# Transformer stack with dilated, sink, and differential attention plus FFN branches

A Trainium2 kernel in raw Bass, and a series of changes to it. Each change is traced through the code, then its result is given.

The sync engine streams weight strips into three `raw` slots. The scalar engine copies each strip to a high part, the vector engine subtracts to get the low part, and the tensor engine multiplies; `loaded`, `hi_done`, `lo_done` and `used` pace the slots. A first layer runs 16 attention units and an MLP, then `Fori(0, LAYERS)` repeats a layer of FFN, attention and FFN. In each attention loop the vector engine runs `maxima` for unit i, `reciprocals` for unit i - 1 and `read_out` for unit i - 2, while the scalar engine does the exponentials. In the repeated layers each branch is added to `xres`, which the pool engine has scaled by ALPHA, and a layer norm split between the vector and pool engines follows. All order between engines comes from hand-placed semaphores, and order within an engine, the tensor engine's own matmuls and transposes apart, from explicit drains or from a chain of such semaphores through other engines.

## The inputs

The reference program's inputs, by name, type and shape:

~~~text
x: float32 [1, 256, 1024]
positions: int32 [1, 256]
ln1_g: float32 [1, 1024]
w_in: float32 [1, 1024, 5120]
q_norm_a: float32 [1, 64]
k_norm_a: float32 [1, 64]
q_norm_b: float32 [1, 64]
k_norm_b: float32 [1, 64]
sinks: float32 [1, 8]
w_branch_a: float32 [1, 256, 1024]
w_branch_b: float32 [1, 512, 1024]
w_out: float32 [1, 1024, 1024]
ln2_g: float32 [1, 1024]
w_up: float32 [1, 1024, 4096]
w_down: float32 [1, 4096, 1024]
positions_2: int32 [1, 256]
w_in_2: float32 [2, 1024, 2304]
w_out_2: float32 [2, 1024, 1024]
diff_lambda_2: float32 [2, 4, 64]
diff_subln_g_2: float32 [2, 128]
swa_sink_2: float32 [2, 8]
ffn1_w_in_2: float32 [2, 1024, 5632]
ffn1_w_out_2: float32 [2, 2816, 1024]
ffn2_w_in_2: float32 [2, 1024, 5632]
ffn2_w_out_2: float32 [2, 2816, 1024]
ln_g_2: float32 [2, 3, 1024]
ln_b_2: float32 [2, 3, 1024]
~~~

## The kernel

This version passes the check below. Parts that the changes do not touch are left out, as marked.

~~~python
import math
from contextlib import ExitStack
import numpy as np
import concourse.bass as bass
from concourse import mybir
P = 128
TOK = 256
TT = TOK // P
DM = 1024
KD = DM // P
HD = 64
N1 = 5120
DIL_W = 768
DIL_G, DIL_SLOTS = 3, 4
V1, QB1, KB1, VB1, QKV1 = 2 * DIL_W, 3 * DIL_W, 3 * DIL_W + 512, 3 * DIL_W + 640, 3 * DIL_W + 768
OA_W = DIL_SLOTS * HD
FF1 = 4 * DM
N2 = 2304
DK2, DV2, SQ2, SK2, SV2 = 512, 1024, 1536, 2048, 2176
FF2 = 2816
LAYERS = 2
KV = 2
ALPHA = (2.0 * LAYERS) ** 0.25
EPS1, EPS2 = 1e-6, 1e-5
LAMBDA_INIT = [0.8 - 0.6 * math.exp(-0.3 * l) for l in range(LAYERS)]
SCALE = HD ** -0.5
NEG = -1e30
ROPE1, ROPE2 = 8, 32
ROPES = ROPE1 + ROPE2
INV_FREQ = [float(v) for v in np.concatenate([
    np.float32(500000.0) ** (-np.arange(0, 16, 2, dtype=np.float32) / np.float32(16)),
    np.float32(10000.0) ** (-np.arange(0, 64, 2, dtype=np.float32) / np.float32(64))]).astype(np.float32)]
TWO_PI = (6.28125, 1.9350051879882812e-3, 3.0199159819567528e-7)
ROUND = 1.5 * 2.0 ** 23
PI_LOW = 3.1415925
SLOTS = 3
BW = 512
STRIP = (3, 3, 2)
# ... lines 39 to 41 left out
STEP_BLOCKS = (1, 1, 1, 1, 1, 1, 1, 1, 1, 1, 2, 2, 2, 2, 2, 2, 2, 0)
NORMS = ((24, 0), (24, 0), (10, QB1), (10, QB1))
MLP_S = FF1 // BW
FFN_H = BW // 2
FFN_S = FF2 // FFN_H
PROJ2 = ((0, BW), (DK2, BW), (SQ2, BW), (SK2, 2 * KV * HD), (DV2, BW))
S2 = len(PROJ2)
T_BRANCH = S1
T_WOUT1 = T_BRANCH + 1
T_MLP = T_WOUT1 + 2
T_LAYER = T_MLP + 2 * MLP_S
L_PROJ = FFN_S
L_WOUT = L_PROJ + S2
L_FFN2 = L_WOUT + 2
L_TRIPLES = L_FFN2 + FFN_S
UNITS = 16
# ... lines 58 to 64 left out
ALU = mybir.AluOpType
ACT = mybir.ActivationFunctionType
AX = mybir.AxisListType
def build(nc, x, positions, ln1_g, w_in, q_norm_a, k_norm_a, q_norm_b, k_norm_b, sinks, w_branch_a,
# ... lines 69 to 85 left out
    with ctx:
        def sb(name, shape, dt=F32):
            return ctx.enter_context(nc.sbuf_tensor(name, shape, dt))
        def sem(name):
            return ctx.enter_context(nc.semaphore(name))
# ... lines 91 to 105 left out
        ln_b = sb("ln_b", [P, DM])
        mask = sb("mask", [P, 6, TOK], BF16)
        ident = sb("ident", [P, P])
        dist = sb("dist", [P, P], I32)
# ... lines 110 to 112 left out
        pos_f = sb("pos_f", [P, 2, TT])
        inv = sb("inv", [P, ROPES])
        ang = sb("ang", [P, TT, ROPES])
        turns = sb("turns", [P, TT, ROPES])
        part = sb("part", [P, TT, ROPES])
        cosb = sb("cosb", [P, TT, ROPES])
        sinb = sb("sinb", [P, TT, ROPES])
        rope = sb("rope", [P, 4, 8 * ROPE2])
        half = sb("half", [P, 24])
        ssum = sb("ssum", [P, 24])
        rstd = sb("rstd", [P, 24])
        stats = sb("stats", [P, TT, 2, 6])
        mv = sb("mv", [P, TT, 2])
        lrs = sb("lrs", [P, TT])
        top = sb("top", [P, 4, 2])
        ntop = sb("ntop", [P, 4, 2])
        dsink = sb("dsink", [P, 4, 2])
        esink = sb("esink", [P, 4, 2])
        den = sb("den", [P, 4, 2])
        rden = sb("rden", [P, 4, 2])
        sink1 = sb("sink1", [P, 8])
        sink2 = sb("sink2", [P, LAYERS, 8])
        sinkc = sb("sinkc", [P, 8])
        dlam = sb("dlam", [P, LAYERS, 4, HD])
        dprod = sb("dprod", [P, LAYERS, 2, HD])
        dsum = sb("dsum", [P, LAYERS, 2])
        dexp = sb("dexp", [P, LAYERS, 2])
        lam = sb("lam", [P, LAYERS])
        lamc = sb("lamc", [P, 1])
# ... lines 142 to 151 left out
        ps = ctx.enter_context(nc.psum_tensor("ps", [P, 8, BW], F32))
        loaded = [sem(f"loaded{j}") for j in range(SLOTS)]
        hi_done = [sem(f"hi_done{j}") for j in range(SLOTS)]
        lo_done = [sem(f"lo_done{j}") for j in range(SLOTS)]
        used = [sem(f"used{j}") for j in range(SLOTS)]
        x_loaded = sem("x_loaded")
        const_loaded = sem("const_loaded")
        g_loaded = sem("g_loaded")
        ident_ready = sem("ident_ready")
        mask_pool = sem("mask_pool")
        mask_mod = sem("mask_mod")
        half_set = sem("half_set")
        consts_set = sem("consts_set")
        ang_ready = sem("ang_ready")
        trig_ready = sem("trig_ready")
        lam_sum = sem("lam_sum")
        lam_exp = sem("lam_exp")
        rms_sum = sem("rms_sum")
        rms_rstd = sem("rms_rstd")
        xt_src = sem("xt_src")
        xt_tr = sem("xt_tr")
        xt_hi_done = sem("xt_hi_done")
        xt_lo_done = sem("xt_lo_done")
# ... lines 175 to 204 left out
        def mlp_up(s):
            return T_MLP if isinstance(s, int) and s == 0 else T_MLP + 2 * s - 1
        def dil_unit(u):
            return u // TT, u % TT
        def pair_unit(u):
            return (u - UNITS // 2) // TT, u % TT
        def masked_rows(first, u):
            if first and u < UNITS // 2:
                w = (u % TT + 1) * P
                return [[(g * w, w, g) for g in range(DIL_G)]]
            w = (u % TT + 1) * P if first else TOK
            kind = 3 if first else 4 + u % TT
            return [[(r * w, w, kind)] for r in range(KV)]
        def mask_of(kind, w):
            return mask[:, kind, TOK - w:TOK]
        def load(sp, slot, t, dst, src, inc=32):
            if not isinstance(t, int) or t > 0:
                sp.wait_ge(lo_done[slot], t)
            if not isinstance(t, int):
                sp.nop()
            sp.dma_start(dst, src).then_inc(loaded[slot], inc)
        def load_strip(sp, t, w, col, width):
            k = 0
            for j, n in enumerate(STRIP):
                load(sp, j, t, raw[j][:, 0:n, 0:width], w[:, k:k + n, ds(col, width)])
                k += n
        def load_ffn_in(sp, t, w, l, s):
            for j in range(2):
                load(sp, j, t, raw[j][:, :, 0:FFN_H], w[l, :, 4 * j:4 * j + 4, ds(s * FFN_H, FFN_H)], 16)
                sp.dma_start(raw[j][:, :, FFN_H:BW],
                             w[l, :, 4 * j:4 * j + 4, ds(s * FFN_H + FF2, FFN_H)]).then_inc(loaded[j], 16)
        def load_ffn_out(sp, t, w, l, s):
            load(sp, 2, t, raw[2][:, :, :].rearrange("p (k h) n -> p k (h n)", h=2), w[l, s, :, :, :])
        def load_down(sp, t, s):
            k = 0
            for j, n in enumerate((2, 1, 1)):
                load(sp, j, t, raw[j][:, 0:2 * n, :].rearrange("p (k h) n -> p k (h n)", h=2),
                     w_down_r[s, :, k:k + n, :])
                k += n
        def load_ln(sp, l, j):
            n = XT1 * (l + 1) + (0, 1, 3)[j]
            sp.wait_ge(xt_src, 2 * n + 2)
            sp.dma_start(ln_g[:, :], ln_g_2[l, j, :].partition_broadcast(P)).then_inc(g_loaded, 16)
            sp.dma_start(ln_b[:, :], ln_b_2[l, j, :].partition_broadcast(P)).then_inc(g_loaded, 16)
        def load_ffn(sp, t, f, l):
            wi, wo = ffn_in_r[f], ffn_out_r[f]
            load_ffn_in(sp, t + 1, wi, l, 1)
            load_ffn_out(sp, t, wo, l, 0)
            load_ffn_in(sp, t + 2, wi, l, 2)
            load_ffn_out(sp, t + 1, wo, l, 1)
            load_ln(sp, l, 2 * f)
            with sp.Fori(3, FFN_S) as s:
                load_ffn_in(sp, t + s, wi, l, s)
                load_ffn_out(sp, t + s - 1, wo, l, s - 1)
        def load_strip2(sp, t, l, j, slots):
            col, width = PROJ2[j]
            for q in slots:
                k = sum(STRIP[:q])
                load(sp, q, t, raw[q][:, 0:STRIP[q], 0:width], w_in2_r[l, :, k:k + STRIP[q], col:col + width])
        block = ctx.enter_context(nc.Block())
        @block.sync
        def _(sp):
            for t in range(TT):
                sp.dma_start(xres[:, t, :], x_r[:, t, :]).then_inc(x_loaded, 16)
            sp.dma_start(ln_g[:, :], ln1_g[0, :].partition_broadcast(P)).then_inc(g_loaded, 16)
            load_strip(sp, 0, w_in_r, 0, BW)
            with sp.Fori(1, S1) as s:
                load_strip(sp, s, w_in_r, s * BW, BW)
            load(sp, 0, T_BRANCH, raw[0][:, :, :].rearrange("p (k h) n -> p k (h n)", h=2), wa_r[:, 0:2, :])
            for j in (1, 2):
                load(sp, j, T_BRANCH, raw[j][:, :, :].rearrange("p (k h) n -> p k (h n)", h=2),
                     wb_r[:, 2 * j - 2:2 * j, :])
            for s in range(2):
                load_strip(sp, T_WOUT1 + s, w_out_r, s * BW, BW)
            sp.wait_ge(xt_src, 2)
            sp.dma_start(ln_g[:, :], ln2_g[0, :].partition_broadcast(P)).then_inc(g_loaded, 16)
            load_strip(sp, T_MLP, w_up_r, 0, BW)
            with sp.Fori(1, MLP_S) as s:
                load_strip(sp, T_MLP - 1 + s * 2, w_up_r, s * BW, BW)
                load_down(sp, T_MLP + s * 2, s - 1)
            load_down(sp, T_LAYER - 1, MLP_S - 1)
            load_ffn_in(sp, T_LAYER, ffn_in_r[0], 0, 0)
            with sp.Fori(0, LAYERS) as l:
                t = T_LAYER + L_TRIPLES * l
                load_ffn(sp, t, 0, l)
                load_strip2(sp, t + L_PROJ, l, 0, (0, 1))
                load_ffn_out(sp, t + FFN_S - 1, ffn_out_r[0], l, FFN_S - 1)
                load_strip2(sp, t + L_PROJ, l, 0, (2,))
                for j in range(1, S2):
                    load_strip2(sp, t + L_PROJ + j, l, j, (0, 1, 2))
                load_ln(sp, l, 1)
                for s in range(2):
                    load_strip(sp, t + L_WOUT + s, w_out2_r[l], s * BW, BW)
                load_ffn_in(sp, t + L_FFN2, ffn_in_r[1], l, 0)
                load_ffn(sp, t + L_FFN2, 1, l)
                load_ffn_in(sp, t + L_TRIPLES, ffn_in_r[0], LAYERS - 1 - l, 0)
                load_ffn_out(sp, t + L_FFN2 + FFN_S - 1, ffn_out_r[1], l, FFN_S - 1)
            for t in range(TT):
                sp.wait_ge(xt_src, 2 * (XT1 + XT1 * LAYERS) + t + 1)
                sp.dma_start(out_r[:, t, :], xres[:, t, :]).then_inc(stored, 16)
            sp.wait_ge(stored, 16 * TT)
        def rsqrt(pool, dst, src, scale, eps, done):
            pool.nop()
            pool.tensor_scalar(dst, src, scale, eps, ALU.mult, ALU.add)
            pool.drain()
            pool.tensor_tensor(dst, dst, half[:, 0:dst.shape[-1]], ALU.pow).then_inc(done, 1)
        def scale_residual(pool, n, q):
            pool.wait_ge(xt_tr, 4 * n + 4)
            pool.nop()
            pool.tensor_scalar(xres[:, :, :], xres[:, :, :], ALPHA, 0.0, ALU.mult, ALU.add).then_inc(x_scaled, 1)
        def norm_pool(pool, q):
            for t in range(TT):
                pool.wait_ge(var_ready, 2 * q + t + 1)
                rsqrt(pool, lrs[:, t:t + 1], mv[:, t, 1:2], 1.0, EPS2, lrs_ready)
            for t in range(TT):
                pool.wait_ge(ln_scaled, 2 * q + t + 1)
                pool.tensor_tensor(xres[:, t, :], xres[:, t, :], ln_b[:, :], ALU.add).then_inc(xt_src, 1)
        def rms_pool(pool, i):
            for t in range(TT):
                pool.wait_ge(rms_sum, 2 * i + t + 1)
                rsqrt(pool, lrs[:, t:t + 1], mv[:, t, 1:2], 1.0 / DM, EPS1, rms_rstd)
        @block.gpsimd
        def _(pool):
            pool.memset(half[:, :], -0.5).then_inc(half_set, 1)
            pool.memset(ident[:, :], 0.0)
            pool.drain()
            pool.affine_select(out=ident[:, :], in_=ident[:, :], compare_op=ALU.not_equal, fill=1.0,
                               base=0, pattern=[[-1, P]], channel_multiplier=1).then_inc(ident_ready, 1)
            with nc.allow_non_contiguous_dma(reason="positions, one to a partition"):
                pool.dma_start(pos_i[:, 0, :], positions.rearrange("a (t p) -> p (a t)", p=P)).then_inc(const_loaded, 16)
                pool.dma_start(pos_i[:, 1, :], positions_2.rearrange("a (t p) -> p (a t)", p=P)).then_inc(const_loaded, 16)
            for j, g in enumerate((q_norm_a, k_norm_a, q_norm_b, k_norm_b)):
                pool.dma_start(gain[:, j, :], g[0, :].partition_broadcast(P)).then_inc(const_loaded, 16)
            pool.dma_start(sink1[:, :], sinks[0, :].partition_broadcast(P)).then_inc(const_loaded, 16)
            pool.dma_start(sink2[:, :, :], swa_sink_2.partition_broadcast(P)).then_inc(const_loaded, 16)
            pool.dma_start(subg[:, :, :], diff_subln_g_2.partition_broadcast(P)).then_inc(const_loaded, 16)
            pool.dma_start(dlam[:, :, :, :], diff_lambda_2.partition_broadcast(P)).then_inc(const_loaded, 16)
            rms_pool(pool, 0)
            for j, f in enumerate(INV_FREQ):
                pool.memset(inv[:, j:j + 1], f)
            pool.memset(mask[:, :, :], 0.0)
            pool.iota(dist[:, :], [[1, P]], base=P, channel_multiplier=-1).then_inc(consts_set, 1)
            pool.drain()
            pool.wait_ge(mask_mod, 1)
            for kind in range(5):
                pool.affine_select(out=mask[:, kind, P:TOK], in_=mask[:, kind, P:TOK], compare_op=ALU.is_ge,
                                   fill=NEG, base=0, pattern=[[-1, P]], channel_multiplier=1)
            for kind, least in ((0, 0), (5, 0), (3, 1)):
                pool.affine_select(out=mask[:, kind, 0:P], in_=mask[:, kind, 0:P], compare_op=ALU.is_ge,
                                   fill=NEG, base=-least, pattern=[[1, P]], channel_multiplier=-1)
            pool.drain().then_inc(mask_pool, 1)
            for i, (heads, _) in enumerate(NORMS):
                pool.wait_ge(head_ss, i + 1)
                rsqrt(pool, rstd[:, 0:heads], ssum[:, 0:heads], 1.0 / HD, EPS1, head_rstd)
            for s in range(S1_GATES, S1):
                pool.wait_ge(proj_out, 2 * s + 2)
                g = gates[:, :, (s - S1_GATES) * BW:(s - S1_GATES + 1) * BW]
                pool.tensor_scalar(g, g, 0.5, 0.5, ALU.mult, ALU.add).then_inc(gate_half, 1)
            rms_pool(pool, 1)
            with pool.Fori(0, LAYERS) as l:
                n, q = XT1 * (l + 1), 3 * l
                scale_residual(pool, n, q)
                norm_pool(pool, q)
                scale_residual(pool, n + 1, q + 1)
                pool.wait_ge(o_out, UNITS * (l + 1) + UNITS // 2)
                pool.tensor_tensor(square[:, 0:TT * BW].rearrange("p (t n) -> p t n", t=TT), heads_out[:, :, 0:BW],
                                   heads_out[:, :, 0:BW], ALU.mult).then_inc(dsq, 1)
                pool.wait_ge(dsum_ready, l + 1)
                rsqrt(pool, drs[:, :], dss[:, :], 1.0 / (2 * HD), EPS2, drs_ready)
                norm_pool(pool, q + 1)
                scale_residual(pool, n + 3, q + 2)
                norm_pool(pool, q + 2)
        def split_hi(act, slot, t, n, width=BW):
            act.wait_ge(loaded[slot], 32 * (t + 1))
            if not isinstance(t, int) or t > 0:
                act.wait_ge(used[slot], t)
            act.activation(whi[slot][:, 0:n, 0:width], raw[slot][:, 0:n, 0:width], ACT.Copy).then_inc(hi_done[slot], 1)
        def split_lo(dve, slot, t, n, width=BW):
            dve.wait_ge(hi_done[slot], t + 1)
            dve.tensor_tensor(wlo[slot][:, 0:n, 0:width], raw[slot][:, 0:n, 0:width],
                              whi[slot][:, 0:n, 0:width].bitcast(F32), ALU.subtract).then_inc(lo_done[slot], 1)
        def split_round(split, eng, t, width=BW, after=(3, 3), after_width=BW):
            split(eng, 2, t, STRIP[2], width)
            split(eng, 0, t + 1, after[0], after_width)
            split(eng, 1, t + 1, after[1], after_width)
        def gate_plan():
            blocks, at = [], 0
            for n in STEP_BLOCKS:
                blocks.append(range(at, at + n))
                at += n
            assert at == (S1 - S1_SOLID) * KD
            step_of = {b: i for i, r in enumerate(blocks) for b in r}
            ends = [step_of[s * KD + sum(STRIP[:j + 1]) - 1] for s in range(S1 - S1_SOLID) for j in range(SLOTS)]
            splits = {0: [(2, S1_SOLID, STRIP[2])]}
            for c in range(3, len(ends) + 3):
                s, j = S1_SOLID + c // 3, c % 3
                splits.setdefault(ends[c - 3] + 1, []).append((j, s, STRIP[j] if s < S1 else 4))
            reads = {ends[3 * s + 2] + 1: S1_SOLID + s for s in range(S1 - S1_SOLID)}
            return blocks, splits, reads
        def xt_act(act, n, tiles=KD):
            for t in range(TT):
                for b in range(2):
                    m = min(4, tiles - 4 * b)
                    act.wait_ge(xt_tr, 4 * n + 2 * t + b + 1)
                    act.activation(xt_hi[:, 4 * b:4 * b + m, t * P:(t + 1) * P],
                                   ps[:, 2 * t + b, 0:m * P].rearrange("p (k n) -> p k n", k=m),
                                   ACT.Copy).then_inc(xt_hi_done, 1)
        def paired(ap, heads):
            return ap.rearrange("p (g r d) -> p r g d", r=KV, d=HD)[:, heads // 4]
        def read_strip(act, done, parts, banks, func=ACT.Copy, scale=1.0):
            act.wait_ge(used[2], done)
            for t in range(TT):
                for col, width, dst in parts:
                    src, d = ps[:, banks[t], col:col + width], dst(t)
                    if len(d.shape) == 3:
                        src = src.rearrange("p (g d) -> p g d", d=HD)
                    m = act.activation(d, src, func, scale=scale)
                m.then_inc(proj_out, 1)
        def read_proj1(act, s):
# ... lines 424 to 432 left out
            read_strip(act, s + 1, parts, (2 * (s % 2), 2 * (s % 2) + 1))
        def read_gate(act, s):
            c = (s - S1_GATES) * BW
            read_strip(act, s + 1, [(0, BW, lambda t: gates[:, t, c:c + BW])], (0, 1), ACT.Tanh, 0.5)
# ... lines 437 to 450 left out
        def set_of(first, u):
            b = 2 + 2 * (u % 2) if first else 2 * (u % 3)
            return ps[:, b:b + 2, :].rearrange("p b n -> p (b n)")
        def width_of(first, u):
            if first and u < UNITS // 2:
                return DIL_G * P * (u % TT + 1)
            if first:
                return KV * P * (u % TT + 1)
            return TOK if u < UNITS // 2 else KV * TOK
        def exps(act, first, base, u):
# ... lines 461 to 475 left out
            for r in range(KV):
                act.activation(e[:, r * w:(r + 1) * w], e[:, r * w:(r + 1) * w], ACT.Exp,
                               bias=ntop[:, i, r:r + 1], accum_out=den[:, i, r:r + 1])
            act.activation(esink[:, i, :], dsink[:, i, :], ACT.Exp).then_inc(e_ready, 1)
        def read_pt(act, first, base, u):
            w = width_of(first, u)
            act.wait_ge(pt_ready, base + u + 1)
            if u >= 2:
                act.wait_ge(o_ready, base + u - 1)
            act.activation(ptb[u % 2][:, 0:w], set_of(first, u)[:, 0:w], ACT.Copy).then_inc(pt_out, 1)
        def head_square(act, i):
            heads, col = NORMS[i]
            if i > 0:
                act.wait_ge(head_ss, i)
            act.drain()
            act.activation(square[:, 0:heads * HD], proj[:, i % 2, col:col + heads * HD], ACT.Square).then_inc(head_sq, 1)
        def rms_act(act, i):
            for t in range(TT):
                act.activation(normed[:, t, :], xres[:, t, :], ACT.Square,
                               accum_out=mv[:, t, 1:2]).then_inc(rms_sum, 1)
        def hidden_act(act, g, done, par, ffn):
            act.wait_ge(used[1 if ffn else 2], done)
            w = FFN_H if ffn else BW
            for t in range(TT):
                o = act.activation(hid_a[:, t, 0:w], ps[:, 2 * par + t, 0:w], ACT.Silu if ffn else ACT.Relu)
            o.then_inc(hid_act, 1)
        def ht_act(act, g, par, ffn):
            act.wait_ge(hid_tr, g + 1)
            k = (FFN_H if ffn else BW) // P
            src = ps[:, 2 * par:2 * par + k // 2, :].rearrange("p b n -> p (b n)")
            act.activation(ht_hi[:, 0:k, :].rearrange("p k n -> p (k n)"), src, ACT.Copy).then_inc(ht_hi_done, 1)
# ... lines 507 to 534 left out
        def _(act):
            split_hi(act, 0, 0, 3)
            act.wait_ge(x_loaded, 16 * TT)
            rms_act(act, 0)
            split_hi(act, 1, 0, 3)
# ... lines 540 to 554 left out
            head_square(act, 3)
            read_gate(act, S1_GATES)
            read_qk(act, 0, range(6), 6, QK1_TILES, 2)
            _, splits, reads = gate_plan()
            for i in range(UNITS + 2):
                if i == UNITS // 2:
                    read_qk(act, 0, range(6, QK1_BANKS), 6, QK1_TILES, 2)
                if i < UNITS:
                    exps(act, True, 0, i)
                if 1 <= i <= UNITS:
                    read_pt(act, True, 0, i - 1)
                if i in reads:
                    read_gate(act, reads[i])
                for j, s, n in splits.get(i, []):
                    split_hi(act, j, s, n)
            for i in sorted(k for k in (*splits, *reads) if k >= UNITS + 2):
                if i in reads:
                    read_gate(act, reads[i])
                for j, s, n in splits.get(i, []):
                    split_hi(act, j, s, n)
            xt_act(act, 1, 6)
            split_hi(act, 0, T_WOUT1, 3)
            split_hi(act, 1, T_WOUT1, 3)
            xt_act(act, 2)
            split_round(split_hi, act, T_WOUT1)
            split_round(split_hi, act, T_WOUT1 + 1)
            act.wait_ge(res_ready, 2)
            rms_act(act, 1)
            xt_act(act, 3)
            def step(s, par, after=(3, 3)):
                hidden_act(act, s - 1, mlp_up(s - 1) + 1, 1 - par, False)
                mlp_split(split_hi, act, T_MLP, s, lambda: ht_act(act, s - 1, 1 - par, False), after)
            split_round(split_hi, act, T_MLP)
            step(1, 1)
# ... lines 589 to 625 left out
        def xt_dve(dve, n, tiles=KD):
            for t in range(TT):
                for b in range(2):
                    m = min(4, tiles - 4 * b)
                    ks, tok = slice(4 * b, 4 * b + m), slice(t * P, (t + 1) * P)
                    dve.wait_ge(xt_hi_done, 4 * n + 2 * t + b + 1)
                    dve.tensor_tensor(xt_lo[:, ks, tok], ps[:, 2 * t + b, 0:m * P].rearrange("p (k n) -> p k n", k=m),
                                      xt_hi[:, ks, tok].bitcast(F32), ALU.subtract).then_inc(xt_lo_done, 1)
        def maxima(dve, first, base, u):
            if u >= 3:
                dve.wait_ge(pt_ready, base + u - 2)
            dve.wait_ge(s_ready, base + u + 1)
            dve.nop()
            i = u % 4
            e, s = ebuf[u % 3], set_of(first, u)
            if u < UNITS // 2:
                if first:
                    w = width_of(first, u)
                    n = w // DIL_G
                    dve.tensor_tensor_reduce(e[:, 0:w].rearrange("p (g n) -> p g n", g=DIL_G),
                                             s[:, 0:w].rearrange("p (g n) -> p g n", g=DIL_G),
                                             mask[:, 0:DIL_G, TOK - n:TOK], SCALE, -3e38, ALU.add, ALU.max, top[:, i, 0:1])
                    dve.drain()
                    dve.tensor_scalar(ntop[:, i, 0:1], top[:, i, 0:1], -1.0, None, ALU.mult).then_inc(top_ready, 1)
                    return
                dve.tensor_reduce(top[:, i, :], s.rearrange("p (r n) -> p r n", r=2)[:, :, 0:TOK], AX.X, ALU.max)
                dve.drain()
                dve.tensor_scalar(ntop[:, i, :], top[:, i, :], -SCALE, None, ALU.mult).then_inc(top_ready, 1)
                return
            w = width_of(first, u) // KV
            kind = 3 if first else 4 + u % TT
            for r in range(KV):
                dve.tensor_tensor_reduce(e[:, r * w:(r + 1) * w], s[:, r * BW:r * BW + w], mask[:, kind, TOK - w:TOK],
                                         SCALE, -3e38, ALU.add, ALU.max, top[:, i, r:r + 1])
            g = (u - UNITS // 2) // TT
            sk = (sink1 if first else sinkc)[:, g:8:4]
            dve.drain()
            dve.tensor_tensor(top[:, i, :], top[:, i, :], sk, ALU.max)
            dve.drain()
            dve.tensor_tensor(dsink[:, i, :], sk, top[:, i, :], ALU.subtract)
            dve.tensor_scalar(ntop[:, i, :], top[:, i, :], -1.0, None, ALU.mult).then_inc(top_ready, 1)
        def reciprocals(dve, first, base, u, layer):
            dve.wait_ge(e_ready, base + u + 1)
            i = u % 4
            if first and u < UNITS // 2:
                dve.reciprocal(rden[:, i, 0:1], den[:, i, 0:1])
                return
            if u >= UNITS // 2:
                dve.tensor_tensor(den[:, i, :], den[:, i, :], esink[:, i, :], ALU.add)
                dve.drain()
                dve.reciprocal(rden[:, i, :], den[:, i, :])
                return
            e = ebuf[u % 3]
            dve.reciprocal(rden[:, i, :], den[:, i, :])
            dve.drain()
            dve.tensor_tensor(rden[:, i, 1:2], rden[:, i, 1:2], lamc[:, :], ALU.mult)
            dve.drain()
            dve.tensor_scalar(e[:, TOK:2 * TOK], e[:, TOK:2 * TOK], rden[:, i, 1:2], None, ALU.mult)
            dve.drain()
            dve.scalar_tensor_tensor(e[:, 0:TOK], e[:, 0:TOK], rden[:, i, 0:1], e[:, TOK:2 * TOK],
                                     ALU.mult, ALU.subtract).then_inc(a_ready, 1)
        def read_out(dve, first, base, u):
            dve.wait_ge(o_ready, base + u + 1)
            o, qt = ps[:, 6 + u % 2, :], u % TT
            if not first and u < UNITS // 2:
                h = u // TT
                dve.tensor_copy(heads_out[:, qt, h * 2 * HD:(h + 1) * 2 * HD], o[:, 0:2 * HD]).then_inc(o_out, 1)
                return
            if u < UNITS // 2:
                cols = [u // TT * HD]
            else:
                g = (u - UNITS // 2) // TT
                cols = [(OA_W if first else BW) + (4 * r + g) * HD for r in range(KV)]
            for r, c in enumerate(cols):
                m = dve.tensor_scalar(heads_out[:, qt, c:c + HD], o[:, r * HD:(r + 1) * HD],
                                      rden[:, u % 4, r:r + 1], None, ALU.mult)
            m.then_inc(o_out, 1)
        def sum_squares(dve, i):
            heads = NORMS[i][0]
            dve.wait_ge(head_sq, i + 1)
            dve.tensor_reduce(ssum[:, 0:heads], square[:, 0:heads * HD].rearrange("p (h d) -> p h d", d=HD),
                              AX.X, ALU.add).then_inc(head_ss, 1)
        def rotate(dve, x1, x2, cos, sin, t1, t2, t3, t4):
            dve.tensor_tensor(t1, x1, cos, ALU.mult)
# ... lines 710 to 715 left out
        def norm_heads(dve, i):
            heads, col = NORMS[i]
            t = i % 2
            v = proj[:, t, col:col + heads * HD].rearrange("p (h d) -> p h d", d=HD)
            dve.wait_ge(head_rstd, i + 1)
            dve.tensor_tensor(v, v, rstd[:, 0:heads].unsqueeze(2).to_broadcast([P, heads, HD]), ALU.mult)
            dve.drain()
            if i < 2:
                g = v.rearrange("p (g h) d -> p g h d", g=2)
                dve.tensor_tensor(g, g, gain[:, 0:2, :].unsqueeze(2).to_broadcast([P, 2, 12, HD]), ALU.mult)
            else:
                dve.tensor_tensor(v[:, 0:8, :], v[:, 0:8, :], gain[:, 2:3, :].to_broadcast([P, 8, HD]), ALU.mult)
                dve.tensor_tensor(v[:, 8:10, :], v[:, 8:10, :], gain[:, 3:4, :].to_broadcast([P, 2, HD]), ALU.mult)
            dve.drain()
            if i == 0:
                dve.wait_ge(trig_ready, 1)
            tmp = [rope[:, j, 0:heads * ROPE1].rearrange("p (h d) -> p h d", d=ROPE1) for j in range(4)]
            c, s = (z[:, t:t + 1, 0:ROPE1].to_broadcast([P, heads, ROPE1]) for z in (cosb, sinb))
            rotate(dve, v[:, :, 0:ROPE1], v[:, :, ROPE1:2 * ROPE1], c, s, *tmp).then_inc(roped, 1)
# ... lines 735 to 761 left out
        def ht_dve(dve, g, par, ffn):
            dve.wait_ge(ht_hi_done, g + 1)
            k = (FFN_H if ffn else BW) // P
            src = ps[:, 2 * par:2 * par + k // 2, :].rearrange("p b n -> p (b n)")
            dve.tensor_tensor(ht_lo[:, 0:k, :].rearrange("p k n -> p (k n)"), src,
                              ht_hi[:, 0:k, :].bitcast(F32).rearrange("p k n -> p (k n)"),
                              ALU.subtract).then_inc(ht_lo_done, 1)
        def ffn_dve(dve, t, g, after):
            def step(s, par, n=(4, 4)):
# ... lines 771 to 779 left out
            with dve.Fori(3, FFN_S - 2, 2) as s:
                step(s, 1)
                step(s + 1, 0)
            step(FFN_S - 2, 1)
            step(FFN_S - 1, 0, after)
            hidden_dve(dve, g + FFN_S - 1, 0, True)
            ht_dve(dve, g + FFN_S - 1, 0, True)
            split_lo(dve, 2, t + FFN_S - 1, 4)
        def norm_dve(dve, q, done, ffn):
            dve.wait_ge(x_scaled, q + 1)
            if not ffn:
                for h in range(2):
                    dve.wait_ge(used[2], done - 1 + h)
                    for t in range(TT):
                        xs = xres[:, t, h * BW:(h + 1) * BW]
                        dve.tensor_tensor(xs, xs, ps[:, 2 * h + t, :], ALU.add)
            else:
                dve.wait_ge(used[2], done)
            for t in range(TT):
                if ffn:
                    dve.scalar_tensor_tensor(xres[:, t, :], ps[:, 4 + 2 * t:6 + 2 * t, :].rearrange("p b n -> p (b n)"),
                                             0.5, xres[:, t, :], ALU.mult, ALU.add)
                dve.drain()
                for h in range(2):
                    dve.bn_stats(stats[:, t, h, :], xres[:, t, h * BW:(h + 1) * BW])
                dve.drain()
                dve.bn_aggr(mv[:, t, :], stats[:, t, :, :].rearrange("p h n -> p (h n)")).then_inc(var_ready, 1)
            dve.wait_ge(g_loaded, 32 * (q + 2))
            for t in range(TT):
                dve.wait_ge(lrs_ready, 2 * q + t + 1)
                dve.tensor_scalar(xres[:, t, :], xres[:, t, :], mv[:, t, 0:1], lrs[:, t:t + 1], ALU.subtract, ALU.mult)
                dve.drain()
                dve.tensor_tensor(xres[:, t, :], xres[:, t, :], ln_g[:, :], ALU.mult).then_inc(ln_scaled, 1)
        def angles(dve):
            dve.wait_ge(consts_set, 1)
# ... lines 815 to 831 left out
            dve.drain()
            dve.tensor_scalar(part[:, :, :], part[:, :, :], math.pi / 2, None, ALU.add).then_inc(ang_ready, 1)
        def stride_masks(dve):
            for b, bits in enumerate((3, 15)):
# ... lines 836 to 842 left out
        def lambdas_sums(dve):
            dve.tensor_tensor(dprod[:, :, :, :], dlam[:, :, 0:4:2, :], dlam[:, :, 1:4:2, :], ALU.mult)
            dve.drain()
            dve.tensor_reduce(dsum[:, :, :], dprod[:, :, :, :], AX.X, ALU.add).then_inc(lam_sum, 1)
        def lambdas(dve):
            dve.wait_ge(lam_exp, 1)
            for l, init in enumerate(LAMBDA_INIT):
                dve.scalar_tensor_tensor(lam[:, l:l + 1], dexp[:, l, 0:1], init, dexp[:, l, 1:2], ALU.add, ALU.subtract)
                dve.tensor_scalar(subg[:, l, :], subg[:, l, :], 1.0 - init, None, ALU.mult)
        @block.vector
        def _(dve):
# ... lines 854 to 866 left out
                if s == 4:
                    norm_heads(dve, 0)
                    sum_squares(dve, 1)
                if s == 5:
                    norm_heads(dve, 1)
            sum_squares(dve, 2)
            norm_heads(dve, 2)
            sum_squares(dve, 3)
            _, splits, _ = gate_plan()
            for i in range(UNITS + 2):
                if i < UNITS:
                    maxima(dve, True, 0, i)
                if 1 <= i <= UNITS:
                    reciprocals(dve, True, 0, i - 1, None)
                if i >= 2:
                    if i == UNITS + 1:
                        dve.drain()
                    read_out(dve, True, 0, i - 2)
                if i == 2:
                    norm_heads(dve, 3)
                for j, s, n in splits.get(i, []):
                    split_lo(dve, j, s, n)
            dve.drain().then_inc(xt_src, 2)
            for i in sorted(k for k in splits if k >= UNITS + 2):
                for j, s, n in splits[i]:
                    split_lo(dve, j, s, n)
            xt_dve(dve, 1, 6)
            dve.wait_ge(gate_half, S1 - S1_GATES)
            dve.wait_ge(used[0], T_BRANCH + 1)
            for t in range(TT):
                dve.tensor_tensor(mixed[:, t, :], ps[:, 2 * t:2 * t + 2, :].rearrange("p b n -> p (b n)"),
                                  gates[:, t, 0:DM], ALU.mult)
            split_lo(dve, 0, T_WOUT1, 3)
            dve.wait_ge(used[2], T_BRANCH + 1)
            for t in range(TT):
                dve.tensor_tensor(mix_b[:, t, :], ps[:, 4 + 2 * t:6 + 2 * t, :].rearrange("p b n -> p (b n)"),
                                  gates[:, t, DM:2 * DM], ALU.mult)
                dve.drain()
                dve.tensor_tensor(mixed[:, t, :], mixed[:, t, :], mix_b[:, t, :], ALU.add).then_inc(xt_src, 1)
            split_lo(dve, 1, T_WOUT1, 3)
            xt_dve(dve, 2)
# ... lines 908 to 918 left out
            def step(s, par, after=(3, 3)):
                hidden_dve(dve, s - 1, 1 - par, False)
                mlp_split(split_lo, dve, T_MLP, s, lambda: ht_dve(dve, s - 1, 1 - par, False), after)
# ... lines 922 to 934 left out
            for t in range(TT):
                dve.tensor_tensor(xres[:, t, :], xres[:, t, :], ps[:, 4 + 2 * t:6 + 2 * t, :].rearrange("p b n -> p (b n)"),
                                  ALU.add).then_inc(xt_src, 1)
            with dve.Fori(0, LAYERS) as l:
                t, g, n, q = T_LAYER + L_TRIPLES * l, MLP_S + 2 * FFN_S * l, XT1 * (l + 1), 3 * l
# ... lines 940 to 942 left out
                dve.tensor_copy(sinkc[:, :], sink2[:, ds(l, 1), :])
                dve.tensor_copy(subgc[:, :], subg[:, ds(l, 1), :])
                xt_dve(dve, n)
                ffn_dve(dve, t, g, STRIP)
# ... lines 947 to 950 left out
                        rotate_strip(dve, l, j - 1)
                    after = PROJ2[j + 1][1] if j + 1 < S2 else BW
                    split_round(split_lo, dve, t + L_PROJ + j, PROJ2[j][1], after_width=after)
                for i in range(UNITS + 2):
                    if i < UNITS:
                        maxima(dve, False, base, i)
                    if 1 <= i <= UNITS:
                        reciprocals(dve, False, base, i - 1, l)
                    if i >= 2:
                        if i == UNITS + 1:
                            dve.drain()
                        read_out(dve, False, base, i - 2)
                    if i == 4:
                        split_lo(dve, 2, t + L_WOUT, 2)
                    if i == UNITS // 2 + 3:
                        dve.wait_ge(dsq, l + 1)
                        dve.tensor_reduce(dss[:, :].rearrange("p (t h) -> p t h", t=TT),
                                          square[:, 0:TT * BW].rearrange("p (t h d) -> p t h d", t=TT, d=2 * HD),
                                          AX.X, ALU.add).then_inc(dsum_ready, 1)
                    if i == UNITS // 2 + 5:
                        dve.wait_ge(drs_ready, l + 1)
                        v = heads_out[:, :, 0:BW].rearrange("p t (h d) -> p t h d", d=2 * HD)
                        for k in range(TT):
                            dve.tensor_tensor(v[:, k], v[:, k], drs[:, 4 * k:4 * k + 4].unsqueeze(2)
                                              .to_broadcast([P, 4, 2 * HD]), ALU.mult)
                        dve.drain()
                        for k in range(TT):
# ... lines 978 to 1003 left out
        def strip(pe, t, banks, width=BW, between=None, at=2):
            for k in range(KD):
                strip_block(pe, t, k, banks, width)
                if between is not None and k == at:
                    between()
        def pair(par):
            return (2 * par, 2 * par + 1)
        def xt_pe(pe, n, src, tiles=KD):
            for t in range(TT):
                pe.wait_ge(xt_src, 2 * n + t + 1)
                for b in range(2):
                    for i, k in enumerate(range(4 * b, min(4 * b + 4, tiles))):
                        m = pe.transpose(ps[:, 2 * t + b, i * P:(i + 1) * P], src[:, t, k * P:(k + 1) * P], ident[:, :])
                    m.then_inc(xt_tr, 1)
            pe.wait_ge(xt_lo_done, 4 * n + 4)
        def qk_pe(pe, base, events, bank0, banks, src, tiles):
# ... lines 1020 to 1027 left out
        def qk_src1(tile, t):
            c = tile * P if tile < 12 else QB1 + (tile - 12) * P
            return proj[:, t, c:c + P]
        def qk_src2(tile, t):
            c = tile * P if tile < 8 else SQ2 + (tile - 8) * P
            return proj[:, t, c:c + P]
# ... lines 1034 to 1110 left out
        FFN_DOWN = ((2, (0, 1)),)
        MLP_DOWN = ((0, (0, 1)), (1, (2,)), (2, (3,)))
        def ffn_pe(pe, t, g):
            def step(s, par, first=False):
                ffn_in(pe, t + s, par, lambda: hid_tr_pe(pe, g + s - 1, 1 - par, True))
                down(pe, t + s - 1, FFN_DOWN, g + s - 1, first, False)
# ... lines 1117 to 1125 left out
        def _(pe):
# ... lines 1127 to 1130 left out
            with pe.Fori(2, S1_GATES, 2) as s:
                for par in range(2):
                    pe.wait_ge(proj_out, 2 * (s + par) - 2)
                    strip(pe, s + par, pair(par))
            pe.wait_ge(proj_out, 2 * (S1_GATES - 1))
            strip(pe, S1_GATES, pair(0))
            pe.wait_ge(roped, 2)
            qk_pe(pe, 0, range(6), 6, 2, qk_src1, QK1_TILES)
            blocks, _, _ = gate_plan()
            pe.wait_ge(proj_out, 2 * S1_GATES)
            for i in range(UNITS + 2):
                if i == 0:
# ... lines 1143 to 1172 left out
            def step(s, par, first=False):
                strip(pe, mlp_up(s), pair(par), between=lambda: hid_tr_pe(pe, s - 1, 1 - par, False))
                down(pe, T_MLP + 2 * s, MLP_DOWN, s - 1, first, False)
# ... lines 1176 to 1189 left out
                def turn(events, heads):
                    pe.wait_ge(roped, 4 * (l + 1) + heads)
                    qk_pe(pe, qk, events, 4, 3, qk_src2, QK2_TILES)
# ... lines 1193 to 1215 left out
_INS = ['x', 'positions', 'ln1_g', 'w_in', 'q_norm_a', 'k_norm_a', 'q_norm_b', 'k_norm_b', 'sinks', 'w_branch_a',
# ... lines 1217 to 1219 left out
def kernel(**inputs):
# ... lines 1221 to 1224 left out
    for name in _INS:
        a = np.ascontiguousarray(inputs[name])
        arrays[f"in_{name}_dram"] = a
        args.append(nc.dram_tensor(f"in_{name}_dram", a.shape, mybir.dt.from_np(a.dtype), kind="ExternalInput").ap())
    args.append(nc.dram_tensor("out_0_dram", (1, TOK, DM), F32, kind="ExternalOutput").ap())
# ... lines 1230 to 1233 left out
~~~

## The check

Each version is built for the chip and then run in the instruction-level simulator with its race detector on. The run must end, and the outputs must be finite and agree with the reference within bounds. A version can fail by a data race (a PSUM bank conflict among them), a semaphore race, a deadlock, NaN or inf, wrong values, a read of memory that it has not written, or a refusal by the build. The simulator fills memory that was never written with NaN and refuses most reads of bytes that still belong to an earlier tile.

## Change 1, to the kernel above

~~~diff
--- before.py
+++ after.py
@@ -221,7 +221,7 @@
             if not isinstance(t, int) or t > 0:
                 sp.wait_ge(lo_done[slot], t)
             if not isinstance(t, int):
-                sp.nop()
+                sp.wait_ge(x_loaded, 16 * TT)
             sp.dma_start(dst, src).then_inc(loaded[slot], inc)
         def load_strip(sp, t, w, col, width):
             k = 0
@@ -304,13 +304,13 @@
                 sp.dma_start(out_r[:, t, :], xres[:, t, :]).then_inc(stored, 16)
             sp.wait_ge(stored, 16 * TT)
         def rsqrt(pool, dst, src, scale, eps, done):
-            pool.nop()
+            pool.wait_ge(half_set, 1)
             pool.tensor_scalar(dst, src, scale, eps, ALU.mult, ALU.add)
             pool.drain()
             pool.tensor_tensor(dst, dst, half[:, 0:dst.shape[-1]], ALU.pow).then_inc(done, 1)
         def scale_residual(pool, n, q):
             pool.wait_ge(xt_tr, 4 * n + 4)
-            pool.nop()
+            pool.wait_ge(x_loaded, 16 * TT)
             pool.tensor_scalar(xres[:, :, :], xres[:, :, :], ALPHA, 0.0, ALU.mult, ALU.add).then_inc(x_scaled, 1)
         def norm_pool(pool, q):
             for t in range(TT):
@@ -635,7 +635,7 @@
             if u >= 3:
                 dve.wait_ge(pt_ready, base + u - 2)
             dve.wait_ge(s_ready, base + u + 1)
-            dve.nop()
+            dve.wait_ge(mask_pool, 1)
             i = u % 4
             e, s = ebuf[u % 3], set_of(first, u)
             if u < UNITS // 2:
@@ -879,8 +879,6 @@
                 if 1 <= i <= UNITS:
                     reciprocals(dve, True, 0, i - 1, None)
                 if i >= 2:
-                    if i == UNITS + 1:
-                        dve.drain()
                     read_out(dve, True, 0, i - 2)
                 if i == 2:
                     norm_heads(dve, 3)
@@ -957,8 +955,6 @@
                     if 1 <= i <= UNITS:
                         reciprocals(dve, False, base, i - 1, l)
                     if i >= 2:
-                        if i == UNITS + 1:
-                            dve.drain()
                         read_out(dve, False, base, i - 2)
                     if i == 4:
                         split_lo(dve, 2, t + L_WOUT, 2)
~~~

The change replaces the nops in load, rsqrt, scale_residual and maxima with waits on x_loaded, half_set and mask_pool, and removes the drain before the last read_out in both attention loops. Two things are to be checked: whether each new wait names a count its semaphore reaches without the waiting engine's later work, and whether the last rden written by reciprocals is complete before read_out reads it.

x_loaded gets 16 from each of the TT = 2 loads that the sync engine issues first, so `16 * TT` = 32 needs nothing later from the sync or pool engine. half_set is raised by the pool's first memset, ahead of every `rsqrt`. mask_pool is raised before the pool's NORMS loop raises head_rstd, and `norm_heads(dve, 2)` has waited for head_rstd 3 before the first `maxima`. All these counts are reached.

Unit 15 uses rden column 15 % 4 = 3. Its `dve.reciprocal(rden[:, i, :], den[:, i, :])` is issued at i = 16, after the drain inside `reciprocals`, and carries no `then_inc`. At i = 16 `read_out` for unit 14 follows; at i = 17 neither `maxima` nor `reciprocals` runs, and `read_out` takes `rden[:, u % 4, r:r + 1]` as its scalar. Its only wait, on o_ready, counts nothing of that reciprocal. The Trainium skill's page "VectorE: DVE Perf Modes" has one intervening vector op remove a stale scalar read, so a chip would likely not be harmed, but the race detector wants a drain or semaphore. The first loop meets this data race on rden; the layer loop repeats it.

Verdict: it fails with a data race.

Result: the version failed with a data race.

~~~text
RaceCondition: Single-core race (core 0)
READ(rden) without proper synchronization with prior op WRITE(rden) which is DVE instruction #226, but this READ is only synchronized with DVE instructions through #225.
Prior Instruction I-2526 : DVE Reciprocal out=[dt.float32@rden_set+6:[[8, 128], [1, 2]]] in=[dt.float32@den_set+6:[[8, 128], [1, 2]]] 
Current Instruction I-2533 : DVE TensorScalarPtr wait:S[o_ready]>=16 out=[dt.float32@proj_set+3520:[[6144, 128], [1, 64]]] in=[dt.float32@ps_set+3584:[[4096, 128], [1, 64]], dt.float32@rden_set+6:[[8, 128], [1, 1]]] op0=AluOpType.mult reverse0=False op1=AluOpType.bypass reverse1=False apply_transpose=False is_tensor_scalar_addr=False is_scalar_tensor_tensor=False is_tensor_tensor_scan=False negate_second_output=False 
~~~

## Change 2, to the kernel above

~~~diff
--- before.py
+++ after.py
@@ -957,8 +957,6 @@
                     if 1 <= i <= UNITS:
                         reciprocals(dve, False, base, i - 1, l)
                     if i >= 2:
-                        if i == UNITS + 1:
-                            dve.drain()
                         read_out(dve, False, base, i - 2)
                     if i == 4:
                         split_lo(dve, 2, t + L_WOUT, 2)
~~~

The change removes the drain that the vector engine issues before the last read_out in the attention loop of the repeated layers. Two things are to be checked: whether the rden column that reciprocals writes for the last unit is complete before read_out takes it as a scalar, and whether the unit before it still has a drain between its reciprocals and its read_out.

UNITS is 16. At i = 16 `maxima` is past its range and `reciprocals` runs for unit 15: it adds esink to den, drains, and issues `dve.reciprocal(rden[:, i, :], den[:, i, :])` on column 15 % 4 = 3, with no `then_inc`. `read_out` for unit 14 comes next. At i = 17 `maxima` and `reciprocals` are both out of range; `read_out` for unit 15 waits on o_ready and takes `rden[:, u % 4, r:r + 1]` as a scalar. The reciprocal carries no increment and o_ready counts nothing of it; the drain at `if i == UNITS + 1:` was the line that closed it.

Unit 14 is different. Its reciprocal is issued at i = 15, and the drain inside `reciprocals` for unit 15 comes at i = 16, ahead of `read_out` for unit 14. Units up to 13 have a drain in `maxima` two units later.

So only unit 15's column is read with its write open, a data race on rden. The Trainium skill's page "VectorE: DVE Perf Modes" says one intervening vector op removes such a stale read, so a chip would likely not be harmed; the race detector's rule is broken all the same.

Verdict: it fails with a data race.

Result: the version failed with a data race.

~~~text
RaceCondition: Single-core race (core 0)
READ(rden) without proper synchronization with prior op WRITE(rden) which is DVE instruction #638, but this READ is only synchronized with DVE instructions through #637.
Prior Instruction I-3403 : DVE Reciprocal out=[dt.float32@rden_set+6:[[8, 128], [1, 2]]] in=[dt.float32@den_set+6:[[8, 128], [1, 2]]] 
Current Instruction I-3408 : DVE TensorScalarPtr wait:S[o_ready]>=R[DVE_tmp_3382] out=[dt.float32@proj_set+3776:[[6144, 128], [1, 64]]] in=[dt.float32@ps_set+3584:[[4096, 128], [1, 64]], dt.float32@rden_set+6:[[8, 128], [1, 1]]] op0=AluOpType.mult reverse0=False op1=AluOpType.bypass reverse1=False apply_transpose=False is_tensor_scalar_addr=False is_scalar_tensor_tensor=False is_tensor_tensor_scan=False negate_second_output=False 
~~~

## Change 3, to the kernel above

~~~diff
--- before.py
+++ after.py
@@ -569,7 +569,8 @@
                     split_hi(act, j, s, n)
             for i in sorted(k for k in (*splits, *reads) if k >= UNITS + 2):
                 if i in reads:
-                    read_gate(act, reads[i])
+                    c = (reads[i] - S1_GATES) * BW
+                    read_strip(act, reads[i] + 1, lambda t: gates[:, t, c:c + BW], (0, 1), func=ACT.Tanh, scale=0.5)
                 for j, s, n in splits.get(i, []):
                     split_hi(act, j, s, n)
             xt_act(act, 1, 6)
@@ -635,7 +636,6 @@
             if u >= 3:
                 dve.wait_ge(pt_ready, base + u - 2)
             dve.wait_ge(s_ready, base + u + 1)
-            dve.nop()
             i = u % 4
             e, s = ebuf[u % 3], set_of(first, u)
             if u < UNITS // 2:
@@ -648,14 +648,14 @@
                     dve.drain()
                     dve.tensor_scalar(ntop[:, i, 0:1], top[:, i, 0:1], -1.0, None, ALU.mult).then_inc(top_ready, 1)
                     return
-                dve.tensor_reduce(top[:, i, :], s.rearrange("p (r n) -> p r n", r=2)[:, :, 0:TOK], AX.X, ALU.max)
+                dve.tensor_reduce(top[:, i, :], s[:, 0:2 * TOK].rearrange("p (r n) -> p r n", r=2), AX.X, ALU.max)
                 dve.drain()
                 dve.tensor_scalar(ntop[:, i, :], top[:, i, :], -SCALE, None, ALU.mult).then_inc(top_ready, 1)
                 return
             w = width_of(first, u) // KV
             kind = 3 if first else 4 + u % TT
             for r in range(KV):
-                dve.tensor_tensor_reduce(e[:, r * w:(r + 1) * w], s[:, r * BW:r * BW + w], mask[:, kind, TOK - w:TOK],
+                dve.tensor_tensor_reduce(e[:, r * w:(r + 1) * w], s[:, r * w:(r + 1) * w], mask[:, kind, TOK - w:TOK],
                                          SCALE, -3e38, ALU.add, ALU.max, top[:, i, r:r + 1])
             g = (u - UNITS // 2) // TT
             sk = (sink1 if first else sinkc)[:, g:8:4]
~~~

The change calls read_strip directly in the scalar engine's trailing gate loop, drops the nop in maxima, and has maxima read paired scores at contiguous offsets in set_of. Two things are to be checked: whether every read_strip call actually made receives parts as (col, width, dst) triples, and whether the r = 1 scores lie in ps at the columns from which maxima now reads them.

The trailing loop visits keys of `splits` and `reads` that are at least `UNITS + 2` = 18. STEP_BLOCKS sums to 24 = 3 · KD, so `ends` has nine entries: blocks 2, 5, 7, 10, 13, 15, 18, 21, 23 fall in steps 2, 5, 7, 10, 11, 12, 14, 15, 16. The keys are those plus 1, with 0 added for `splits`, so 17 is the largest. The loop body never runs, and the `read_strip` call that passes a bare lambda as parts is never made.

The tensor engine's score products are not changed, and the kernel reads the second head at `s[:, r * BW:r * BW + w]`: for r = 1, columns from 512, the second bank of `set_of`. The new line reads `s[:, r * w:(r + 1) * w]`, from 128 or 256, inside the first bank. For unit 8 of the first layer, w = 128 and columns 128:256 lie in a set whose columns 0:384 unit 6 used. `tensor_tensor_reduce` writes these stale numbers, masked, into e, and `exps` exponentiates e. Heads with r = 1 therefore get wrong weights. The `tensor_reduce` for paired maxima has the same slip, 256:512 for 512:768, but first runs in the later layers.

Verdict: it gives wrong values.

Result: the version gave wrong values.

~~~text
output 0 (1, 256, 1024): relative error 4.779e-01 (under 2e-2 is asked for); farthest at (0, 162, 78): -1.061569094657898 for 1.333322525024414
~~~

## Change 4, to the kernel above

~~~diff
--- before.py
+++ after.py
@@ -635,9 +635,11 @@
             if u >= 3:
                 dve.wait_ge(pt_ready, base + u - 2)
             dve.wait_ge(s_ready, base + u + 1)
-            dve.nop()
             i = u % 4
             e, s = ebuf[u % 3], set_of(first, u)
+            g = (u - UNITS // 2) // TT
+            if u >= UNITS // 2:
+                dve.tensor_copy(dsink[:, i, :], (sink1 if first else sinkc)[:, g:8:4])
             if u < UNITS // 2:
                 if first:
                     w = width_of(first, u)
@@ -657,12 +659,10 @@
             for r in range(KV):
                 dve.tensor_tensor_reduce(e[:, r * w:(r + 1) * w], s[:, r * BW:r * BW + w], mask[:, kind, TOK - w:TOK],
                                          SCALE, -3e38, ALU.add, ALU.max, top[:, i, r:r + 1])
-            g = (u - UNITS // 2) // TT
-            sk = (sink1 if first else sinkc)[:, g:8:4]
-            dve.drain()
-            dve.tensor_tensor(top[:, i, :], top[:, i, :], sk, ALU.max)
-            dve.drain()
-            dve.tensor_tensor(dsink[:, i, :], sk, top[:, i, :], ALU.subtract)
+            dve.drain()
+            dve.tensor_tensor(top[:, i, :], top[:, i, :], dsink[:, i, :], ALU.max)
+            dve.drain()
+            dve.tensor_tensor(dsink[:, i, :], dsink[:, i, :], top[:, i, :], ALU.subtract)
             dve.tensor_scalar(ntop[:, i, :], top[:, i, :], -1.0, None, ALU.mult).then_inc(top_ready, 1)
         def reciprocals(dve, first, base, u, layer):
             dve.wait_ge(e_ready, base + u + 1)
~~~

The change makes maxima copy the sink columns into dsink before the score reductions, use that copy for the maximum and the subtraction, and drop its nop. Two things are to be checked: whether the scalar engine has finished reading dsink[:, i, :] for unit u - 4 before the copy overwrites it, and whether the copy is complete before the ALU.max instruction reads it.

In `exps` the instruction that reads the column, `act.activation(esink[:, i, :], dsink[:, i, :], ACT.Exp).then_inc(e_ready, 1)`, itself raises e_ready. For unit u - 4 the vector engine waits for that count, base + u - 3, in `reciprocals` at iteration u - 3, three iterations before `maxima` for unit u. For u = 8 to 11 unit u - 4 is below 8 and the column's previous user is unit 12 to 15 of the layer before, if there is one, whose `reciprocals` have also waited. The scalar engine is done with the column when the copy is issued.

The copy stands after the s_ready wait; two `tensor_tensor_reduce` instructions follow, then `dve.drain()`, then the `ALU.max` that reads dsink. The drain closes copy and reductions together. Between the copy and the old place of the sink read no wait stands, so sink1 and sinkc are read under the same semaphores as before. The vector engine writes sinkc itself, at the start of the layer, and the drains in `maxima` for units 0 to 7 stand between that write and the copy.

A second drain separates the maximum from the subtraction, which computes sink minus top in place over exactly the same two columns. The nop did no work and raised nothing; e, top, ntop and dsink get the same values.

Verdict: it passes the check.

Result: the version passed the check.

## Change 5, on top of change 4

~~~diff
--- before.py
+++ after.py
@@ -119,6 +119,8 @@
         sinb = sb("sinb", [P, TT, ROPES])
         rope = sb("rope", [P, 4, 8 * ROPE2])
         half = sb("half", [P, 24])
+        ln_eps = sb("ln_eps", [P, 1])
+        per_head = sb("per_head", [P, 1])
         ssum = sb("ssum", [P, 24])
         rstd = sb("rstd", [P, 24])
         stats = sb("stats", [P, TT, 2, 6])
@@ -160,7 +162,6 @@
         ident_ready = sem("ident_ready")
         mask_pool = sem("mask_pool")
         mask_mod = sem("mask_mod")
-        half_set = sem("half_set")
         consts_set = sem("consts_set")
         ang_ready = sem("ang_ready")
         trig_ready = sem("trig_ready")
@@ -230,9 +231,8 @@
                 k += n
         def load_ffn_in(sp, t, w, l, s):
             for j in range(2):
-                load(sp, j, t, raw[j][:, :, 0:FFN_H], w[l, :, 4 * j:4 * j + 4, ds(s * FFN_H, FFN_H)], 16)
-                sp.dma_start(raw[j][:, :, FFN_H:BW],
-                             w[l, :, 4 * j:4 * j + 4, ds(s * FFN_H + FF2, FFN_H)]).then_inc(loaded[j], 16)
+                load(sp, j, t, raw[j][:, :, FFN_H:BW], w[l, :, 4 * j:4 * j + 4, ds(s * FFN_H + FF2, FFN_H)], 16)
+                sp.dma_start(raw[j][:, :, 0:FFN_H], w[l, :, 4 * j:4 * j + 4, ds(s * FFN_H, FFN_H)]).then_inc(loaded[j], 16)
         def load_ffn_out(sp, t, w, l, s):
             load(sp, 2, t, raw[2][:, :, :].rearrange("p (k h) n -> p k (h n)", h=2), w[l, s, :, :, :])
         def load_down(sp, t, s):
@@ -297,25 +297,22 @@
                     load_strip(sp, t + L_WOUT + s, w_out2_r[l], s * BW, BW)
                 load_ffn_in(sp, t + L_FFN2, ffn_in_r[1], l, 0)
                 load_ffn(sp, t + L_FFN2, 1, l)
-                load_ffn_in(sp, t + L_TRIPLES, ffn_in_r[0], LAYERS - 1 - l, 0)
+                load_ffn_in(sp, t + L_TRIPLES, ffn_in_r[0], LAYERS - 1, 0)
                 load_ffn_out(sp, t + L_FFN2 + FFN_S - 1, ffn_out_r[1], l, FFN_S - 1)
             for t in range(TT):
                 sp.wait_ge(xt_src, 2 * (XT1 + XT1 * LAYERS) + t + 1)
                 sp.dma_start(out_r[:, t, :], xres[:, t, :]).then_inc(stored, 16)
             sp.wait_ge(stored, 16 * TT)
         def rsqrt(pool, dst, src, scale, eps, done):
-            pool.nop()
             pool.tensor_scalar(dst, src, scale, eps, ALU.mult, ALU.add)
             pool.drain()
             pool.tensor_tensor(dst, dst, half[:, 0:dst.shape[-1]], ALU.pow).then_inc(done, 1)
-        def scale_residual(pool, n, q):
-            pool.wait_ge(xt_tr, 4 * n + 4)
-            pool.nop()
-            pool.tensor_scalar(xres[:, :, :], xres[:, :, :], ALPHA, 0.0, ALU.mult, ALU.add).then_inc(x_scaled, 1)
         def norm_pool(pool, q):
             for t in range(TT):
                 pool.wait_ge(var_ready, 2 * q + t + 1)
-                rsqrt(pool, lrs[:, t:t + 1], mv[:, t, 1:2], 1.0, EPS2, lrs_ready)
+                pool.tensor_tensor(lrs[:, t:t + 1], mv[:, t, 1:2], ln_eps[:, :], ALU.add)
+                pool.drain()
+                pool.tensor_tensor(lrs[:, t:t + 1], lrs[:, t:t + 1], half[:, 0:1], ALU.pow).then_inc(lrs_ready, 1)
             for t in range(TT):
                 pool.wait_ge(ln_scaled, 2 * q + t + 1)
                 pool.tensor_tensor(xres[:, t, :], xres[:, t, :], ln_b[:, :], ALU.add).then_inc(xt_src, 1)
@@ -325,7 +322,9 @@
                 rsqrt(pool, lrs[:, t:t + 1], mv[:, t, 1:2], 1.0 / DM, EPS1, rms_rstd)
         @block.gpsimd
         def _(pool):
-            pool.memset(half[:, :], -0.5).then_inc(half_set, 1)
+            pool.memset(half[:, :], -0.5)
+            pool.memset(ln_eps[:, :], EPS2 / ALPHA ** 2)
+            pool.memset(per_head[:, :], 1.0 / (2 * HD))
             pool.memset(ident[:, :], 0.0)
             pool.drain()
             pool.affine_select(out=ident[:, :], in_=ident[:, :], compare_op=ALU.not_equal, fill=1.0,
@@ -362,17 +361,18 @@
                 pool.tensor_scalar(g, g, 0.5, 0.5, ALU.mult, ALU.add).then_inc(gate_half, 1)
             rms_pool(pool, 1)
             with pool.Fori(0, LAYERS) as l:
-                n, q = XT1 * (l + 1), 3 * l
-                scale_residual(pool, n, q)
+                q = 3 * l
                 norm_pool(pool, q)
-                scale_residual(pool, n + 1, q + 1)
                 pool.wait_ge(o_out, UNITS * (l + 1) + UNITS // 2)
                 pool.tensor_tensor(square[:, 0:TT * BW].rearrange("p (t n) -> p t n", t=TT), heads_out[:, :, 0:BW],
                                    heads_out[:, :, 0:BW], ALU.mult).then_inc(dsq, 1)
                 pool.wait_ge(dsum_ready, l + 1)
-                rsqrt(pool, drs[:, :], dss[:, :], 1.0 / (2 * HD), EPS2, drs_ready)
+                pool.tensor_tensor(drs[:, :], dss[:, :], per_head[:, :].to_broadcast([P, TT * 4]), ALU.mult)
+                pool.drain()
+                pool.tensor_scalar(drs[:, :], drs[:, :], 1.0, EPS2, ALU.mult, ALU.add)
+                pool.drain()
+                pool.tensor_tensor(drs[:, :], drs[:, :], half[:, 0:TT * 4], ALU.pow).then_inc(drs_ready, 1)
                 norm_pool(pool, q + 1)
-                scale_residual(pool, n + 3, q + 2)
                 norm_pool(pool, q + 2)
         def split_hi(act, slot, t, n, width=BW):
             act.wait_ge(loaded[slot], 32 * (t + 1))
@@ -786,19 +786,18 @@
             ht_dve(dve, g + FFN_S - 1, 0, True)
             split_lo(dve, 2, t + FFN_S - 1, 4)
         def norm_dve(dve, q, done, ffn):
-            dve.wait_ge(x_scaled, q + 1)
             if not ffn:
                 for h in range(2):
                     dve.wait_ge(used[2], done - 1 + h)
                     for t in range(TT):
                         xs = xres[:, t, h * BW:(h + 1) * BW]
-                        dve.tensor_tensor(xs, xs, ps[:, 2 * h + t, :], ALU.add)
+                        dve.scalar_tensor_tensor(xs, ps[:, 2 * h + t, :], 1.0 / ALPHA, xs, ALU.mult, ALU.add)
             else:
                 dve.wait_ge(used[2], done)
             for t in range(TT):
                 if ffn:
                     dve.scalar_tensor_tensor(xres[:, t, :], ps[:, 4 + 2 * t:6 + 2 * t, :].rearrange("p b n -> p (b n)"),
-                                             0.5, xres[:, t, :], ALU.mult, ALU.add)
+                                             0.5 / ALPHA, xres[:, t, :], ALU.mult, ALU.add)
                 dve.drain()
                 for h in range(2):
                     dve.bn_stats(stats[:, t, h, :], xres[:, t, h * BW:(h + 1) * BW])
@@ -873,6 +872,7 @@
             norm_heads(dve, 2)
             sum_squares(dve, 3)
             _, splits, _ = gate_plan()
+            dve.wait_ge(mask_pool, 1)
             for i in range(UNITS + 2):
                 if i < UNITS:
                     maxima(dve, True, 0, i)
~~~

The change drops scale_residual and half_set, divides branches by ALPHA with a matching ln_eps, rewrites the drs steps, reorders load_ffn_in, fixes the prefetch layer and adds a mask_pool wait. Two things are to be checked: whether every access to xres stays ordered against norm_dve's writes without x_scaled, and whether ln_eps and the branch factors give the reference's value in every norm.

Transposes of xres for group n raise xt_tr to 4n + 4; `xt_act` waits for that before raising xt_hi_done, and `xt_dve` waits for xt_hi_done 4n + 4. `xt_pe` waits for xt_src first, which the pool's ln_b addition raises (for the first group at l = 0, the vector engine's own MLP addition), and ends on xt_lo_done, which `xt_dve` raises. So once the tensor engine passes `xt_pe`, the vector engine has seen both that write and the transposes' reads. `norm_dve` still waits on `used[2]` for the products before touching xres. Afterwards var_ready and lrs_ready pass mv and lrs between the two engines, and ln_scaled passes xres to the pool.

Now y' = x + b/ALPHA is the old sum over ALPHA, with 1/ALPHA on the attention arm and 0.5/ALPHA on FFN. Its variance is 1/2 of the old; ln_eps = EPS2/2, so lrs is ALPHA times larger and the product is unchanged in all three norms.

The pool's first drain covers half, ln_eps and per_head; drs is still (dss/128 + EPS2)^-0.5, with drains between. Both DMA halves share one lo_done wait and total 32; only the unused last prefetch changes layer. head_rstd 3 already implies mask_pool.

Verdict: it passes the check.

Result: the version passed the check.
